# A change to a kernel

A Trainium2 kernel in raw Bass. Each change is traced through the code before it is run; then its result is given, and at the end why.

## The inputs

From the reference program:

~~~python
D_MODEL = 1024
BATCH = 1
SEQ = 512
DEPTH = 1
MEM_LEN = 256
D_MIX = D_MODEL
SSD_DIM = D_MIX // 2
SSD_HEAD_DIM = 64
SSD_HEADS = SSD_DIM // SSD_HEAD_DIM
SSD_GROUPS = 2
SSD_STATE = 64
CONV_K = 4
CHUNK = 128
SB_DIM = D_MIX - SSD_DIM
SB_HEAD_DIM = 64
SB_HEADS = SB_DIM // SB_HEAD_DIM
Q_BLOCK = 128
XA_HEADS = 4
XA_HEAD_DIM = 128
XA_DIM = XA_HEADS * XA_HEAD_DIM
D_FF = 4 * D_MODEL
EPS = 1e-5
GN = SSD_GROUPS * SSD_STATE
CONV_DIM = SSD_DIM + 2 * GN
IN_DIM = SSD_DIM + CONV_DIM + SSD_HEADS + 3 * SB_DIM
DEPTH_2 = 2
CHUNK_2 = 64
N_META = 16
N_MIXERS = 2
EPS_2 = 1e-6
GLA_HEADS = 4
GLA_KEY = D_MODEL // 2
GLA_DK = GLA_KEY // GLA_HEADS
GLA_DV = D_MODEL // GLA_HEADS
GLA_GATE_RANK = 16
GLA_TAU = 16.0
GLA_IN = 2 * GLA_KEY + 2 * D_MODEL
ATT_HEADS = 8
ATT_HEAD_DIM = D_MODEL // ATT_HEADS
KV_LATENT = 256
IDX_HEADS = 8
IDX_DIM = 64
TOPK_MAX = 256
DSA_IN = ATT_HEADS * ATT_HEAD_DIM + KV_LATENT + IDX_HEADS * IDX_DIM + IDX_DIM + IDX_HEADS
REL_BUCKETS = 32
def setup_inputs(seed=0):
    out = dict(first_inputs(seed))
    for name, value in second_inputs(seed + 1).items():
        if name != "x":
            out[name + "_2"] = value
    return out
def setup_inputs(seed=0):
    import zlib
    import numpy as np
    out = dict(_drawn_inputs(seed))
    spreads = {}
    factors = {'norm_xa_g': 8.0, 'norm_mem_g': 6.289, 'dsa_g_kv_2': 4.302}
    for name, (base, spread) in spreads.items():
        noise = np.random.default_rng([zlib.crc32(name.encode()), seed]).standard_normal(out[name].shape)
        drawn = base * np.exp(spread * noise) if base else spread * noise
        out[name] = __import__('jax').numpy.asarray(drawn.astype(out[name].dtype))
    for name, factor in factors.items():
        out[name] = (out[name] * factor).astype(out[name].dtype)
    return out
~~~

## The kernel

This version passes the check below. Parts that the changes do not touch are left out, as marked.

~~~python
from contextlib import ExitStack
import numpy as np
import concourse.bass as bass
from concourse import mybir
F32 = mybir.dt.float32
F32R = mybir.dt.float32r
ALU = mybir.AluOpType
ACT = mybir.ActivationFunctionType
AX = mybir.AxisListType
P = 128
D = 1024
KD = D // P
S1 = 512
META = 16
T2 = S1 + META
HALF = T2 // 2
# ... lines 17 to 21 left out
ATT_SCALE = 128.0 ** -0.5
# ... lines 23 to 25 left out
UNIT = 2048
# ... lines 27 to 29 left out
EPS1, EPS2 = 1e-5, 1e-6
LAYERS = [
# ... lines 32 to 37 left out
    ("ff1b", 8, 8, 2, S1, False), ("ff2b", 8, 16, 1, S1, False),
    ("a1", 1, 8, 1, T2, False), ("gq", 2, 8, 2, T2, False), ("gk", 2, 8, 5, T2, True),
# ... lines 40 to 49 stand in the diff
        self.name, self.units, self.kc, self.tpu, self.n, self.token_major = row
        self.unit0, self.tile0 = unit0, tile0
# ... lines 52 to 68 left out
def places(rows):
    out, at = {}, 0
# ... lines 71 to 76 left out
    half, exact = 16, 8
# ... lines 78 to 84 left out
def build(nc, weights, w_uk, w_uv, x_t, mem_t, meta_t, cols, consts, w_a2b, rel_t, rel_dram, out):
# ... lines 86 to 88 left out
    with ctx:
        def sb(name, shape, dt=F32, scope=ctx):
            return scope.enter_context(nc.sbuf_tensor(name, shape, dt))
# ... lines 92 to 94 left out
        def sem(name):
            if name not in sems:
                sems[name] = ctx.enter_context(nc.semaphore(name))
            return sems[name]
        h = sb("h", [P, KD, T2])
        x_hi = sb("x_hi", [P, KD, T2], F32R)
        x_lo = sb("x_lo", [P, KD, T2], F32R)
        w_raw = sb("w_raw", [P, 2, UNIT])
        w_hi = sb("w_hi", [P, 2, UNIT], F32R)
        w_lo = sb("w_lo", [P, 2, UNIT], F32R)
# ... lines 105 to 110 left out
        tmp = sb("tmp", [P, 4, T2])
        lin = [pb("lin0", [P, 2, 512]), pb("lin1", [P, 2, 512])]
        aux = pb("aux", [P, 4, 512])
        def const(name):
            return cst[:, CONSTS.index(name), :]
        def param(name, k=0, rows=P):
            return col[0:rows, col_at[name][0] + k:col_at[name][0] + k + 1]
        phase = ExitStack()
# ... lines 119 to 155 left out
        u_hi = sb("u_hi", [P, 16, T2], F32R, scope=phase)
        u_lo = sb("u_lo", [P, 16, T2], F32R, scope=phase)
# ... lines 158 to 166 left out
        g_phase = ExitStack()
        g_tok = sb("g_tok", [P, 5, S1], scope=g_phase)
# ... lines 169 to 190 stand in the diff
            name = f"{eng.engine.name}_chain"
            chains[name] = chains.get(name, 0) + 1
            ins.then_inc(sem(name), 1)
            eng.wait_ge(sem(name), chains[name])
        def half(ap):
            return ap.rearrange("p (x n) -> p x n", x=2)
        def psum_tile(slot, n):
            return lin[slot][:, :, 0:HALF] if n == T2 else lin[slot][:, 0, 0:n]
        def like_psum(ap, n):
            return half(ap) if n == T2 else ap
        def one(t, k, a, b):
            return t[:, bass.ds(k, 1), a:b].rearrange("p a n -> p (a n)")
        def wide(t, k, n):
            if n == T2:
                return t[:, bass.ds(k, 1), 0:n].rearrange("p a (x n) -> p (a x) n", x=2)
            return one(t, k, 0, n)
        def h_tile(k, n):
            return wide(h, k, n) if n == T2 else one(h, k, META, T2)
        def for_units(eng, L, body):
            if L.units >= 4 and L.units % 2 == 0 and not L.last:
                with eng.Fori(0, L.units // 2) as i:
                    body(0, i)
                    body(1, i)
            else:
                for u in range(L.units):
                    body(u % 2, u // 2)
        def split_hi(act, unit, i, tiles_before):
            s = unit % 2
            if not isinstance(tiles_before, int) or tiles_before:
# ... lines 220 to 239 stand in the diff
                if L.token_major:
                    width = UNIT // L.kc
                    starts = [0, META, META + P, META + 2 * P, META + 3 * P] if L.n == T2 else \
                        range(0, L.n, P)
                else:
                    width = P
                w = [t[:, s, :].rearrange("p (k n) -> p k n", k=L.kc) if L.kc != 6 else
                     t[:, s, 0:6 * 256].rearrange("p (k n) -> p k n", k=6) for t in (w_hi, w_lo)]
                for m in range(L.tpu):
                    slot, before, _ = L.tile(j, m, i)
                    if not isinstance(before, int) or before:
                        pe.wait_ge(sem(f"lin_taken{slot}"), before)
                    for half_n in range(2 if L.n == T2 and not L.token_major else 1):
                        for k in range(L.kc):
                            for p, (wp, xp_) in enumerate(((w[0], hi), (w[0], lo), (w[1], hi))):
                                if L.token_major:
                                    o = lin[slot][:, 0, 0:width]
                                    a, b = xp_[:, k, starts[m]:starts[m] + P], wp[:, k, 0:width]
                                else:
# ... lines 259 to 265 stand in the diff
            for_units(pe, L, unit)
        def act_evacuate(act, L, tile):
            def unit(j, i):
                next_hi(act, L, j, i)
                for m in range(L.tpu):
                    slot, _, n = L.tile(j, m, i)
                    act.wait_ge(sem("lin_done"), n + 1)
                    tile(j, i, m, slot).then_inc(sem(f"lin_taken{slot}"), 1)
# ... lines 274 to 281 stand in the diff
                for m in range(L.tpu):
# ... lines 283 to 285 left out
                    nc.vector.tensor_tensor(ht, ht, psum_tile(slot, L.n), ALU.add)\
                        .then_inc(sem(f"lin_taken{slot}"), 1)
# ... lines 288 to 292 left out
        class Norm:
            def __init__(self, name, k_tiles, n, eps, tiles, gain, hi=None, lo=None, full=None,
                         times=None, bank=0, after=None):
                self.name, self.k, self.n, self.eps = name, k_tiles, n, eps
                self.tiles, self.gain, self.hi, self.lo, self.full = tiles, gain, hi, lo, full
                self.times, self.bank, self.after = times, bank, after
                self.base = dict(norm_counts)
                for what in ("squares", "summed", "ready") + (("scaled", "hi") if full is None else ()):
                    norm_counts[what] += k_tiles
                norm_counts["root"] += 1
            def sem(self, what):
                return sem(f"norm_{what}")
            def wait(self, eng, what, n):
                eng.wait_ge(self.sem(what), self.base[what] + n)
            def sums(self):
                return aux[:, self.bank:self.bank + 2, 0:HALF] if self.n == T2 else \
                    aux[:, self.bank, 0:self.n]
        def pe_norm(pe, N):
            for k in range(N.k):
# ... lines 312 to 318 left out
                mm.then_inc(N.sem("summed"), 1)
# ... lines 320 to 335 left out
                        .then_inc(N.sem("hi"), 1)
        def dve_norm(dve, N):
# ... lines 338 to 343 left out
            for k in range(N.k):
                if N.full is not None:
                    nc.vector.scalar_tensor_tensor(N.full(k), N.tiles(k), N.gain(k), rstd[:, 0:N.n],
                                                   ALU.mult, ALU.mult).then_inc(N.sem("ready"), 1)
# ... lines 348 to 358 left out
                ins.then_inc(N.sem("scaled"), 1)
# ... lines 360 to 365 left out
        def h2(k):
            return h[:, k, :]
        def gains(name):
            return lambda k: param(name, k)
        def cols_of(t, n, first=0):
            return lambda k: t[:, first + k, 0:n]
# ... lines 372 to 383 left out
        for e in range(4):
            n_gla.append(Norm(f"n_gla{e}", 2, T2, EPS2, cols_of(go_t, T2, 2 * e),
                              lambda k, e=e: param("g_gla", 2 * e + k), cols_of(x_hi, T2, 2 * e),
                              cols_of(x_lo, T2, 2 * e), times=cols_of(r_t, T2, 2 * e), bank=2 * (e % 2),
                              after=n_gla[-1] if e else None))
# ... lines 389 to 396 stand in the diff
        def act_projections(act):
            act_evacuate(act, Z, lambda j, i, m, s: nc.scalar.activation(
                one(zs, 4 * i + 2 * j + m, 0, S1), psum_tile(s, S1), ACT.Silu))
# ... lines 400 to 403 left out
            raw, bias = lin[slot][0:8, 0, :], param("dt_bias", 0, 8)
            act.wait_ge(sem("lin_done"), n + 1)
            link(act, nc.scalar.activation(dt_row[:, 0, :], raw, ACT.Abs, bias=bias))
            nc.scalar.activation(dt_row[:, 2, :], raw, ACT.Relu, bias=bias)\
                .then_inc(sem(f"lin_taken{slot}"), 1)
# ... lines 409 to 423 left out
        def dve_projections(dve):
            dve_splits(dve, Z)
            for u in range(XBC.units):
                next_lo(dve, XBC, u % 2, u // 2)
                for m in range(2):
                    t = 2 * u + m
                    slot, before, _ = XBC.tile(u % 2, m, u // 2)
                    dve.wait_ge(sem(f"lin_taken{slot}"), before + 1)
# ... lines 432 to 469 left out
                    nc.tensor.transpose(aux[:, 1, t * P:t * P + P], conv_out[:, t, t0:t0 + P], const("ident"))
                nc.tensor.transpose(lin[1][:, 0, 0:P], conv_out[:, 4, t0:t0 + P], const("ident"))
# ... lines 472 to 561 left out
            def logits(hd, banks, only=None, stop=True):
                r, t = slice(64 * (hd % 2), 64 * (hd % 2) + 64), hd // 2
                for j in ((0, 1, 3, 2) if only is None else (only,)):
                    mm = nc.tensor.matmul(sb_bank(banks, j), k_t[r, t, P * j:P * j + P], q_t[r, t, P * j:S1],
                                          start=True, stop=stop)
                return mm
# ... lines 568 to 635 left out
            def logits(n):
                hd, t = n // 4, n % 4
                if n >= 2:
                    pe.wait_ge(sem("xa_exp"), n - 1)
                nc.tensor.matmul(aux[:, n % 2, 0:MEM], xq_t[:, hd, t * P:t * P + P], xk_t[:, hd, :],
                                 start=True, stop=True).then_inc(sem("xa_logits"), 1)
# ... lines 642 to 727 left out
        TOK = [(0, META)] + [(META + P * i, P) for i in range(4)]
# ... lines 729 to 807 left out
        def pe_gla(pe):
# ... lines 809 to 811 left out
            def new(c):
# ... lines 813 to 818 left out
                mm.then_inc(sem("gla_new"), 1)
            new(0)
            for c, (n, r0, rows) in enumerate(GCHUNK):
# ... lines 822 to 832 left out
                mm.then_inc(sem("gla_read"), 1)
        def act_gla(act):
            for c, (n, r0, rows) in enumerate(GCHUNK):
                t0 = TOK[n][0] + r0
                act.wait_ge(sem("gla_read"), c + 1)
                src = aux[:, 2 + c % 2, :].rearrange("p (f t) -> p f t", f=8)[:, :, 0:rows]
                nc.scalar.activation(go_t[:, :, t0:t0 + rows], src, ACT.Copy).then_inc(sem("gla_out"), 1)
        def dve_gla(dve):
            dve.wait_ge(sem("chunk_decay"), 1)
            for c in range(len(GCHUNK)):
# ... lines 843 to 845 left out
                for e in range(4):
                    s = gla_s[:, c % 2, e, :]
                    if c == 0:
                        ins = nc.vector.tensor_copy(s, gla_new(e))
                    else:
                        if e == 0:
                            dve.wait_ge(sem("gla_state"), 4 * c)
                        ins = nc.vector.scalar_tensor_tensor(
                            s, gla_s[:, (c - 1) % 2, e, :], chunk_decay[:, e, c:c + 1], gla_new(e),
                            ALU.mult, ALU.add)
                    ins.then_inc(sem("gla_state"), 1)
        def act_swiglu(act, L, name):
            def unit(j, i):
                next_hi(act, L, j, i)
# ... lines 860 to 869 stand in the diff
            def unit(j, i):
                next_lo(dve, L, j, i)
                t = 2 * i + j
                gate, before, _ = L.tile(j, 0, i)
# ... lines 874 to 884 stand in the diff
            for part in "ab":
                up = layer[f"up{n}{part}"]
                pe_linear(pe, up, x_hi, x_lo)
                wait_taken(pe, up)
# ... lines 889 to 894 left out
        def mlp_dve(dve, n):
            for part in "ab":
# ... lines 897 to 913 stand in the diff
            parts = ((0, HALF), (HALF, T2)) if n == 4 else ((0, KEYS[n]),)
            for x, (a, b) in enumerate(parts):
                for c in range(more):
                    o = banks[:, x, :] if n == 4 else banks
                    mm = nc.tensor.matmul(o, lhs(c), rhs(c, a, b), start=(c == 0), stop=(c == more - 1))
# ... lines 919 to 943 stand in the diff
                        act.wait_ge(sem("index_added"), step - 1)
                    b = step % 2
                    banks = lin[b][:, :, 0:HALF] if n == 4 else lin[b][:, 0, 0:KEYS[n]]
                    nc.scalar.activation(as_bank(tmp[:, b, 0:KEYS[n]], n), banks, ACT.Relu, scale=IDX_SCALE)\
                        .then_inc(sem("index_relu"), 1)
# ... lines 949 to 963 stand in the diff
                        dve.wait_ge(sem("index_added"), step)
                        ins = nc.vector.scalar_tensor_tensor(s, r, w, s, ALU.mult, ALU.add)
# ... lines 966 to 988 stand in the diff
            n_kv.wait(pe, "ready", 2)
            wait_taken(pe, AQ)
            for n, (t0, rows) in enumerate(BLOCK):
                for c in range(2):
                    at = (2 * n + c) * P
                    mm = nc.tensor.transpose(lin[at // 1024][0:rows, at % 1024 // 512, at % 512:at % 512 + P],
                                             c_t[:, c, t0:t0 + rows], const("ident"))
            mm.then_inc(sem("c_turned"), 1)
        def act_latent(act):
            act.wait_ge(sem("c_turned"), 1)
            for n, (t0, rows) in enumerate(BLOCK):
                at = 2 * n * P
                ins = nc.scalar.activation(c_tok[0:rows, n, :],
# ... lines 1002 to 1132 stand in the diff
                    return nc.scalar.activation(half(ki_t[:, :]), psum_tile(s, T2), ACT.Copy)
# ... lines 1134 to 1140 stand in the diff
            return weights[bass.ds(u, 1), :, :].rearrange("a p n -> (a p) n")
        block = ctx.enter_context(nc.Block())
        @block.sync
        def _(sp):
            sp.dma_start(h[:, :, META:T2], x_t).then_inc(sem("x_loaded"), 16)
            sp.dma_start(h[:, :, 0:META], meta_t).then_inc(sem("meta_loaded"), 16)
            sp.dma_start(cst[:, :, :], consts).then_inc(sem("consts_loaded"), 16)
            for s in range(2):
                sp.dma_start(w_raw[:, s, :], weights[s]).then_inc(sem(f"w_loaded{s}"), 16)
            with sp.Fori(1, n_units // 2) as i:
                for s in range(2):
                    sp.wait_ge(sem("w_lo_ready"), 2 * i + s - 1)
                    sp.dma_start(w_raw[:, s, :], one_unit(2 * i + s)).then_inc(sem(f"w_loaded{s}"), 16)
            if n_units % 2:
                sp.wait_ge(sem("w_lo_ready"), n_units - 2)
                sp.dma_start(w_raw[:, 0, :], weights[n_units - 1]).then_inc(sem("w_loaded0"), 16)
            n_fin2.wait(sp, "ready", 8)
            sp.dma_start(out, h[:, :, META:T2]).then_inc(sem("out_written"), 16)
            sp.wait_ge(sem("out_written"), 16)
        @block.scalar
        def _(act):
# ... lines 1162 to 1211 left out
            act.dma_start(wuk[:, :, :], w_uk).then_inc(sem("wuk_loaded"), 16)
            act.dma_start(wuv[:, :, :, :], w_uv).then_inc(sem("wuv_loaded"), 16)
            act_dsa_projections(act)
            act_index(act)
# ... lines 1216 to 1222 stand in the diff
            wait_taken(act, AOUT)
            act_norm(act, n_ffn1)
# ... lines 1225 to 1227 left out
        def _(pool):
            pool.dma_start(rel_row[:, :], rel_t).then_inc(sem("rel_loaded"), 16)
            pool.wait_ge(sem("rel_loaded"), 16)
            for s, e, b in bucket_runs()[0]:
                ins = nc.gpsimd.tensor_copy(rel_vec[:, s:e], rel_row[:, b:b + 1].broadcast_to([8, e - s]))
            ins.then_inc(sem("rel_spread"), 1)
            pool.wait_ge(sem("rel_spread"), 1)
            pool.dma_start(rel_dram, rel_vec[:, :].unsqueeze(1).broadcast_to([8, P, VEC]))\
# ... lines 1236 to 1244 stand in the diff
        def _(dve):
            nc.vector.memset(eps_t[:, 0:1], EPS1)
            nc.vector.memset(eps_t[:, 1:2], EPS2)
            nc.vector.memset(conv_in[:, :, 0:3], 0.0).then_inc(sem("started"), 1)
# ... lines 1249 to 1255 stand in the diff
            dve_stick(dve)
# ... lines 1257 to 1281 left out
            for L in (KW, QI, C_):
# ... lines 1283 to 1289 stand in the diff
            dve_norm(dve, n_ffn1)
            mlp_dve(dve, 1)
            dve_norm(dve, n_fin2)
        @block.tensor
        def _(pe):
# ... lines 1295 to 1332 left out
            n_ffn0.wait(pe, "ready", 8)
# ... lines 1334 to 1345 stand in the diff
            pe_linear(pe, AOUT, x_hi, x_lo)
            pe_norm(pe, n_ffn1)
            n_ffn1.wait(pe, "ready", 8)
# ... lines 1349 to 1377 left out
        up, down = a["ffn_w_in_2"][n], a["ffn_w_out_2"][n]
# ... lines 1379 to 1384 left out
    kw = np.zeros((D, 256), ds.dtype)
# ... lines 1386 to 1440 left out
~~~

## The check

Each version is built for the chip and then run in the instruction-level simulator with its race detector on. The run must end, and the outputs must be finite and agree with the reference within bounds. A version can fail by a data race, a semaphore race, a deadlock, NaN or inf, wrong values, a read of memory that it has not written, or a refusal by the build. The simulator fills memory that was never written with NaN and refuses most reads of bytes that still belong to an earlier tile.

## Change 1, to the kernel above

~~~diff
--- before.py
+++ after.py
@@ -40,10 +40,10 @@
     ("gv", 4, 8, 5, T2, True), ("gr", 4, 8, 2, T2, False), ("g_out", 4, 8, 2, T2, False),
     ("up0a", 16, 8, 2, T2, False), ("dn0a", 8, 16, 1, T2, False),
     ("up0b", 6, 8, 2, T2, False), ("dn0b", 4, 6, 2, T2, False),
-    ("kw", 1, 8, 2, T2, False), ("qi", 2, 8, 2, T2, False), ("c", 1, 8, 2, T2, False),
-    ("aq", 4, 8, 2, T2, False), ("a_out", 4, 8, 2, T2, False),
-    ("up1a", 16, 8, 2, T2, False), ("dn1a", 8, 16, 1, T2, False),
-    ("up1b", 6, 8, 2, T2, False), ("dn1b", 4, 6, 2, T2, False),
+    ("kw", 1, 8, 2, T2, False), ("qi", 2, 8, 2, S1, False), ("c", 1, 8, 2, T2, False),
+    ("aq", 4, 8, 2, S1, False), ("a_out", 4, 8, 2, S1, False),
+    ("up1a", 16, 8, 2, S1, False), ("dn1a", 8, 16, 1, S1, False),
+    ("up1b", 6, 8, 2, S1, False), ("dn1b", 4, 6, 2, S1, False),
 ]
 class Linear:
     def __init__(self, row, unit0, tile0):
@@ -169,22 +169,25 @@
         g_phase.close()
         go_t = sb("go_t", [P, KD, T2], scope=phase)
         phase.close()
-        ki_t = sb("ki_t", [P, T2], scope=phase)
-        wi_row = sb("wi_row", [8, T2], scope=phase)
-        wi_tok = sb("wi_tok", [P, 5, 8], scope=phase)
-        qi_t = sb("qi_t", [P, 4, T2], scope=phase)
         c_t = sb("c_t", [P, 2, T2], scope=phase)
         c_tok = sb("c_tok", [P, 5, 256], scope=phase)
         scores = sb("scores", [P, 4, T2], scope=phase)
         best = sb("best", [P, 5, 8], scope=phase)
-        aq_t = sb("aq_t", [P, KD, T2], scope=phase)
+        aq_t = sb("aq_t", [P, KD, S1], scope=phase)
         rel_bias = sb("rel_bias", [P, 2, T2], scope=phase)
         wuk = sb("wuk", [P, 8, 256], scope=phase)
         wuv = sb("wuv", [P, 2, 8, P], scope=phase)
-        q_lat = sb("q_lat", [P, 2, T2], scope=phase)
-        u_t = sb("u_t", [P, 2, T2], scope=phase)
-        p_t = sb("p_t", [P, 1808], scope=phase)
-        at_stat = sb("at_stat", [P, 5, 4], scope=phase)
+        at_stat = sb("at_stat", [P, 4, 4], scope=phase)
+        index_phase = ExitStack()
+        ki_t = sb("ki_t", [P, T2], scope=index_phase)
+        wi_row = sb("wi_row", [8, T2], scope=index_phase)
+        wi_tok = sb("wi_tok", [P, 4, 8], scope=index_phase)
+        qi_t = sb("qi_t", [P, 4, S1], scope=index_phase)
+        index_phase.close()
+        q_lat = sb("q_lat", [P, 2, 2, S1], scope=phase)
+        u_t = sb("u_t", [P, 2, S1], scope=phase)
+        p_t = sb("p_t", [P, 2, 4, S1], scope=phase)
+        p_meta_t = sb("p_meta_t", [META, 2, S1], scope=phase)
         phase.close()
         chains = {}
         def link(eng, ins):
@@ -220,20 +223,20 @@
                 act.wait_ge(sem("lin_done"), tiles_before)
             act.wait_ge(sem(f"w_loaded{s}"), 16 * (unit // 2 + 1) + 16 * i)
             nc.scalar.activation(w_hi[:, s, :], w_raw[:, s, :], ACT.Copy).then_inc(sem("w_hi_ready"), 1)
-        def split_lo(dve, unit, i):
+        def split_lo(dve, unit, i, does):
             s = unit % 2
             dve.wait_ge(sem("w_hi_ready"), unit + 1 + 2 * i)
-            nc.vector.tensor_tensor(w_lo[:, s, :], w_raw[:, s, :], w_hi[:, s, :].bitcast(F32),
-                                    ALU.subtract).then_inc(sem("w_lo_ready"), 1)
+            does.tensor_tensor(w_lo[:, s, :], w_raw[:, s, :], w_hi[:, s, :].bitcast(F32),
+                               ALU.subtract).then_inc(sem("w_lo_ready"), 1)
         def next_hi(act, L, j, i):
             if L.last and 2 * i + j == L.units - 1:
                 return
             split_hi(act, L.unit0 + j + 1, i, L.tile(j, 0, i)[2])
-        def next_lo(dve, L, j, i):
+        def next_lo(dve, L, j, i, does=nc.vector):
             if L.last and 2 * i + j == L.units - 1:
                 return
-            split_lo(dve, L.unit0 + j + 1, i)
-        def pe_linear(pe, L, hi, lo):
+            split_lo(dve, L.unit0 + j + 1, i, does)
+        def pe_linear(pe, L, hi, lo, first=0):
             def unit(j, i):
                 s = (L.unit0 + j) % 2
                 pe.wait_ge(sem("w_lo_ready"), L.unit0 + j + 1 + 2 * i)
@@ -259,7 +262,7 @@
                                     n = HALF if L.n == T2 else L.n
                                     o = lin[slot][:, half_n, 0:n]
                                     a = wp[:, k, m * P:(m + 1) * P]
-                                    b = xp_[:, k, half_n * n:half_n * n + n]
+                                    b = xp_[:, k, first + half_n * n:first + half_n * n + n]
                                 last = nc.tensor.matmul(o, a, b, start=(k == 0 and p == 0),
                                                         stop=(k == L.kc - 1 and p == 2))
                     last.then_inc(sem("lin_done"), 1)
@@ -274,8 +277,8 @@
             for_units(act, L, unit)
         def act_splits(act, L):
             for_units(act, L, lambda j, i: next_hi(act, L, j, i))
-        def dve_splits(dve, L):
-            for_units(dve, L, lambda j, i: next_lo(dve, L, j, i))
+        def dve_splits(dve, L, does=nc.vector):
+            for_units(dve, L, lambda j, i: next_lo(dve, L, j, i, does))
         def dve_residual(dve, L):
             def unit(j, i):
                 next_lo(dve, L, j, i)
@@ -389,8 +392,8 @@
         n_ffn0 = Norm("n_ffn0", 8, T2, EPS2, h2, gains("g_ffn0"), cols_of(x_hi, T2), cols_of(x_lo, T2))
         n_mix1 = Norm("n_mix1", 8, T2, EPS2, h2, gains("g_mix1"), cols_of(x_hi, T2), cols_of(x_lo, T2))
         n_kv = Norm("n_kv", 2, T2, EPS2, cols_of(c_t, T2), gains("g_kv"), full=cols_of(c_t, T2))
-        n_ffn1 = Norm("n_ffn1", 8, T2, EPS2, h2, gains("g_ffn1"), cols_of(x_hi, T2), cols_of(x_lo, T2))
-        n_fin2 = Norm("n_fin2", 8, T2, EPS2, h2, gains("g_fin2"), full=h2)
+        n_ffn1 = Norm("n_ffn1", 8, S1, EPS2, h1, gains("g_ffn1"), cols_of(x_hi, S1), cols_of(x_lo, S1))
+        n_fin2 = Norm("n_fin2", 8, S1, EPS2, h1, gains("g_fin2"), full=h1)
         def eps_col(eps):
             return eps_t[:, 0:1] if eps == EPS1 else eps_t[:, 1:2]
         Z, XBC, DT, Q, K, V = (layer[n] for n in ("z", "xbc", "dt", "q", "k", "v"))
@@ -860,10 +863,10 @@
                 t = 2 * i + j
                 gate, _, n = L.tile(j, 0, i)
                 act.wait_ge(sem("lin_done"), n + 1)
-                nc.scalar.activation(half(tmp[:, j, :]), psum_tile(gate, T2), ACT.Silu)\
+                nc.scalar.activation(like_psum(tmp[:, j, 0:L.n], L.n), psum_tile(gate, L.n), ACT.Silu)\
                     .then_inc(sem(f"lin_taken{gate}"), 1)
                 act.wait_ge(sem(f"{name}_act"), t + 1)
-                nc.scalar.activation(one(u_hi, t, 0, T2), tmp[:, 2 + j, :], ACT.Copy)\
+                nc.scalar.activation(one(u_hi, t, 0, L.n), tmp[:, 2 + j, 0:L.n], ACT.Copy)\
                     .then_inc(sem(f"{name}_hi"), 1)
             for_units(act, L, unit)
         def dve_swiglu(dve, L, name):
@@ -874,11 +877,12 @@
                 up, up_before, n = L.tile(j, 1, i)
                 dve.wait_ge(sem(f"lin_taken{gate}"), before + 1)
                 dve.wait_ge(sem("lin_done"), n + 1)
-                nc.vector.tensor_tensor(half(tmp[:, 2 + j, :]), half(tmp[:, j, :]), psum_tile(up, T2), ALU.mult)\
+                nc.vector.tensor_tensor(like_psum(tmp[:, 2 + j, 0:L.n], L.n), like_psum(tmp[:, j, 0:L.n], L.n),
+                                        psum_tile(up, L.n), ALU.mult)\
                     .then_inc(sem(f"{name}_act"), 1)
                 dve.wait_ge(sem(f"{name}_hi"), t + 1)
-                nc.vector.tensor_tensor(one(u_lo, t, 0, T2), tmp[:, 2 + j, :], one(u_hi, t, 0, T2).bitcast(F32),
-                                        ALU.subtract).then_inc(sem(f"lin_taken{up}"), 1)
+                nc.vector.tensor_tensor(one(u_lo, t, 0, L.n), tmp[:, 2 + j, 0:L.n],
+                                        one(u_hi, t, 0, L.n).bitcast(F32), ALU.subtract).then_inc(sem(f"lin_taken{up}"), 1)
                 dve.wait_ge(sem(f"lin_taken{up}"), up_before + 1)
             for_units(dve, L, unit)
         def pe_swiglu(pe, n):
@@ -897,17 +901,19 @@
                 dve_swiglu(dve, layer[f"up{n}{part}"], f"up{n}{part}")
                 dve_residual(dve, layer[f"dn{n}{part}"])
         KW, QI, C_, AQ, AOUT = (layer[n] for n in ("kw", "qi", "c", "aq", "a_out"))
+        TILES = (1, 2, 3, 4)
         KEYS = [META + P * n for n in range(5)]
         BLOCK = [(0, META)] + [(META + P * i, P) for i in range(4)]
-        PT_AT = [0, T2, 2 * T2 - META, 3 * T2 - 2 * META - P, 4 * T2 - 3 * META - 3 * P]
         VEC = T2 + P - 1
         REL0 = T2 - P
+        def queries(n):
+            return slice((n - 1) * P, n * P)
         def scores_of(n):
             return scores[:, n - 1, 0:KEYS[n]]
         def bank_of(n):
             if n == 4:
                 return aux[:, 0:2, 0:HALF]
-            return aux[0:BLOCK[n][1], n % 2, 0:KEYS[n]]
+            return aux[:, (n - 1) % 2, 0:KEYS[n]]
         def as_bank(ap, n):
             return half(ap) if n == 4 else ap
         def pe_keys_times(pe, n, lhs, rhs, more, banks):
@@ -919,25 +925,25 @@
             return mm
         def pe_index(pe):
             wait_taken(pe, C_)
-            for n, (t0, rows) in enumerate(BLOCK):
-                mm = nc.tensor.transpose(aux[0:rows, 3, 8 * n:8 * n + 8], wi_row[0:8, t0:t0 + rows],
+            for n in TILES:
+                t0, rows = BLOCK[n]
+                mm = nc.tensor.transpose(aux[:, 3, 8 * n:8 * n + 8], wi_row[0:8, t0:t0 + rows],
                                          const("ident")[0:8, 0:8])
             mm.then_inc(sem("wi_turned"), 1)
             step = 0
-            for n in (1, 2, 3, 4):
-                t0 = BLOCK[n][0]
+            for n in TILES:
                 for hd in range(8):
                     r = slice(64 * (hd % 2), 64 * (hd % 2) + 64)
                     b = step % 2
                     if step >= 2:
                         pe.wait_ge(sem("index_relu"), step - 1)
                     banks = lin[b][:, :, 0:HALF] if n == 4 else lin[b][:, 0, 0:KEYS[n]]
-                    pe_keys_times(pe, n, lambda c: qi_t[r, hd // 2, t0:t0 + P],
+                    pe_keys_times(pe, n, lambda c: qi_t[r, hd // 2, queries(n)],
                                   lambda c, a, e: ki_t[r, a:e], 1, banks).then_inc(sem("index_dot"), 1)
                     step += 1
         def act_index(act):
             step = 0
-            for n in (1, 2, 3, 4):
+            for n in TILES:
                 for hd in range(8):
                     act.wait_ge(sem("index_dot"), step + 1)
                     if step >= 2:
@@ -949,15 +955,13 @@
                     step += 1
         def dve_index(dve):
             dve.wait_ge(sem("wi_turned"), 1)
-            for n, (t0, rows) in enumerate(BLOCK):
-                ins = nc.vector.tensor_copy(wi_tok[0:rows, n, :], aux[0:rows, 3, 8 * n:8 * n + 8])
-            link(dve, ins)
+            link(dve, nc.vector.tensor_copy(wi_tok[:, :, :], aux[:, 3, 8:40].rearrange("p (n e) -> p n e", n=4)))
             step = 0
-            for n in (1, 2, 3, 4):
+            for n in TILES:
                 s = scores_of(n)
                 for hd in range(8):
                     dve.wait_ge(sem("index_relu"), step + 1)
-                    r, w = tmp[:, step % 2, 0:KEYS[n]], wi_tok[:, n, hd:hd + 1]
+                    r, w = tmp[:, step % 2, 0:KEYS[n]], wi_tok[:, n - 1, hd:hd + 1]
                     if hd == 0:
                         ins = nc.vector.tensor_scalar(s, r, w, None, ALU.mult)
                     else:
@@ -966,23 +970,23 @@
                     ins.then_inc(sem("index_added"), 1)
                     step += 1
             dve.wait_ge(sem("index_added"), step)
-            for n in (1, 2, 3, 4):
+            for n in TILES:
                 ins = nc.vector.memset(scores[0:64, n - 1, KEYS[n] - 64:KEYS[n]], TAKEN)
             ins.then_inc(sem("top_round"), 1)
         def dve_topk(dve):
             with dve.Fori(0, TOPK // 8) as i:
                 dve.wait_ge(sem("top_round"), i + 1)
                 nc.vector.memset(best[:, 4, :], 0.0)
-                for n in (1, 2, 3, 4):
+                for n in TILES:
                     ins = nc.vector.max(best[:, n - 1, :], scores_of(n))
                 ins.then_inc(sem("top_best"), 1)
                 dve.wait_ge(sem("wi_turned"), 1)
                 dve.wait_ge(sem("top_best"), i + 1)
-                for n in (1, 2, 3, 4):
+                for n in TILES:
                     ins = nc.vector.match_replace(scores_of(n), best[:, n - 1, :], scores_of(n), TAKEN)
                 ins.then_inc(sem("top_round"), 1)
             dve.wait_ge(sem("top_round"), TOPK // 8 + 1)
-            for n in (1, 2, 3, 4):
+            for n in TILES:
                 link(dve, nc.vector.tensor_scalar(scores_of(n), scores_of(n), -3.3e38, NEG, ALU.is_gt, ALU.mult))
                 link(dve, nc.vector.memset(scores[0:64, n - 1, KEYS[n] - 64:KEYS[n]], NEG))
         def pe_latent(pe):
@@ -1002,131 +1006,171 @@
                                            lin[at // 1024][0:rows, at % 1024 // 512, at % 512:at % 512 + 256],
                                            ACT.Copy)
             ins.then_inc(sem("c_tok_ready"), 1)
+        HEADS = 8
         def pe_attend(pe):
             pe.wait_ge(sem("wuk_loaded"), 16)
             pe.wait_ge(sem("wuv_loaded"), 16)
             pe.wait_ge(sem("c_tok_ready"), 1)
+            def latent_q(hd):
+                if hd:
+                    pe.wait_ge(sem("at_q_ready"), hd)
+                for c in range(2):
+                    mm = nc.tensor.matmul(lin[0][:, c, :], wuk[:, hd, c * P:c * P + P], aq_t[:, hd, :],
+                                          start=True, stop=True)
+                mm.then_inc(sem("at_q"), 1)
+            def logits(hd, n):
+                m = 4 * hd + n - 1
+                if n == 1:
+                    pe.wait_ge(sem("at_q_ready"), hd + 1)
+                if n == 3:
+                    pe.wait_ge(sem("at_logits_read"), m - 1)
+                elif m and n != 2:
+                    pe.wait_ge(sem("at_logits_read"), m)
+                pe_keys_times(pe, n, lambda c: q_lat[:, hd % 2, c, queries(n)],
+                              lambda c, a, e: c_t[:, c, a:e], 2, bank_of(n)).then_inc(sem("at_logits"), 1)
             def turned(hd, n):
-                m = 5 * hd + n
+                m = 4 * hd + n - 1
                 pe.wait_ge(sem("at_p"), m + 1)
                 if m:
                     pe.wait_ge(sem("at_pt"), m)
+                if hd and n == 1:
+                    pe.wait_ge(sem("at_meta_pt"), hd)
                 for b in range(n + 1):
                     k0, kn = BLOCK[b]
-                    o = aux[0:kn, 3, 0:BLOCK[n][1]] if b == 0 else \
-                        aux[:, 2, (b - 1) * P:b * P]
-                    mm = nc.tensor.transpose(o, tmp[0:BLOCK[n][1], n % 2, k0:k0 + kn],
-                                             const("ident")[0:BLOCK[n][1], 0:BLOCK[n][1]])
+                    o = aux[0:kn, 3, queries(n)] if b == 0 else aux[:, 2, queries(b)]
+                    mm = nc.tensor.transpose(o, tmp[:, n - 1, k0:k0 + kn], const("ident"))
                 mm.then_inc(sem("at_turned"), 1)
-            for hd in range(8):
-                if hd:
-                    pe.wait_ge(sem("at_lo"), hd)
+            def mix(hd, c):
+                if c == 0:
+                    pe.wait_ge(sem("at_meta_pt"), hd + 1)
+                    if hd:
+                        pe.wait_ge(sem("at_lo"), hd)
+                o = lin[1][:, c, :]
+                mm = nc.tensor.matmul(o, c_tok[0:META, 0, c * P:c * P + P], p_meta_t[:, hd % 2, :],
+                                      start=True, stop=False)
+                for b in TILES:
+                    q0 = (b - 1) * P
+                    mm = nc.tensor.matmul(o[:, q0:S1], c_tok[:, b, c * P:c * P + P],
+                                          p_t[:, hd % 2, b - 1, q0:S1], start=False, stop=(b == 4))
+                if c == 1:
+                    mm.then_inc(sem("at_u"), 1)
+            def output(hd):
+                pe.wait_ge(sem("at_u_ready"), hd + 1)
                 for c in range(2):
-                    for x in range(2):
-                        mm = nc.tensor.matmul(lin[c][:, x, 0:HALF], wuk[:, hd, c * P:c * P + P],
-                                              aq_t[:, hd, x * HALF:x * HALF + HALF], start=True, stop=True)
-                mm.then_inc(sem("at_q"), 1)
-                pe.wait_ge(sem("at_q_ready"), hd + 1)
-                for n in range(5):
-                    t0, rows = BLOCK[n]
-                    m = 5 * hd + n
-                    if n == 4:
-                        pe.wait_ge(sem("at_logits_read"), m)
-                    elif m >= 2:
-                        pe.wait_ge(sem("at_logits_read"), m - 1 if n > 1 else m)
-                    pe_keys_times(pe, n, lambda c: q_lat[:, c, t0:t0 + rows],
-                                  lambda c, a, e: c_t[:, c, a:e], 2, bank_of(n)).then_inc(sem("at_logits"), 1)
-                    if n:
-                        turned(hd, n - 1)
-                turned(hd, 4)
-                pe.wait_ge(sem("at_pt"), 5 * hd + 5)
-                for c in range(2):
-                    for x in range(2):
-                        first = True
-                        for b in range(5):
-                            k0, kn = BLOCK[b]
-                            q0 = max(k0, x * HALF)
-                            if q0 >= (x + 1) * HALF:
-                                continue
-                            last_b = 4 if x else 2
-                            at = PT_AT[b] + q0 - k0
-                            mm = nc.tensor.matmul(lin[c][:, x, q0 - x * HALF:HALF], c_tok[0:kn, b, c * P:c * P + P],
-                                                  p_t[0:kn, at:at + (x + 1) * HALF - q0], start=first,
-                                                  stop=(b == last_b))
-                            first = False
-                mm.then_inc(sem("at_u"), 1)
-                pe.wait_ge(sem("at_u_ready"), hd + 1)
-                for x in range(2):
-                    for c in range(2):
-                        mm = nc.tensor.matmul(lin[0][:, x, 0:HALF], wuv[:, c, hd, :],
-                                              u_t[:, c, x * HALF:x * HALF + HALF], start=(c == 0), stop=(c == 1))
+                    mm = nc.tensor.matmul(lin[1][:, 0, :], wuv[:, c, hd, :], u_t[:, c, :],
+                                          start=(c == 0), stop=(c == 1))
                 mm.then_inc(sem("at_o"), 1)
+            latent_q(0)
+            for hd in range(HEADS + 1):
+                now, before = hd < HEADS, hd > 0
+                if now:
+                    logits(hd, 1)
+                    logits(hd, 2)
+                if before:
+                    mix(hd - 1, 0)
+                if now:
+                    turned(hd, 1)
+                    logits(hd, 3)
+                if before:
+                    mix(hd - 1, 1)
+                if now:
+                    turned(hd, 2)
+                    logits(hd, 4)
+                if hd + 1 < HEADS:
+                    latent_q(hd + 1)
+                if now:
+                    turned(hd, 3)
+                if before:
+                    output(hd - 1)
+                if now:
+                    turned(hd, 4)
         def act_attend(act):
             nc.scalar.preload_act_table(ACT.Exp)
-            def p_turned(hd, n):
-                m = 5 * hd + n
-                act.wait_ge(sem("at_turned"), m + 1)
-                rows, q0 = BLOCK[n][1], BLOCK[n][0]
-                for b in range(n + 1):
-                    k0, kn = BLOCK[b]
-                    src = aux[0:kn, 3, 0:rows] if b == 0 else aux[:, 2, (b - 1) * P:b * P]
-                    at = PT_AT[b] + q0 - k0
-                    x = nc.scalar.activation(p_t[0:kn, at:at + rows], src, ACT.Copy)
-                x.then_inc(sem("at_pt"), 1)
-            for hd in range(8):
+            def latent_q(hd):
                 act.wait_ge(sem("at_q"), hd + 1)
-                for c in range(2):
-                    x = nc.scalar.activation(half(q_lat[:, c, :]), lin[c][:, :, 0:HALF], ACT.Copy)
-                x.then_inc(sem("at_q_ready"), 1)
-                for n in range(5):
-                    m = 5 * hd + n
-                    rows = BLOCK[n][1]
-                    act.wait_ge(sem("at_max"), m + 1)
-                    t, st = tmp[0:rows, n % 2, 0:KEYS[n]], at_stat[0:rows, n, :]
-                    nc.scalar.activation(t, t, ACT.Exp, bias=st[:, 1:2], accum_out=st[:, 2:3])\
-                        .then_inc(sem("at_exp"), 1)
-                    if n:
-                        p_turned(hd, n - 1)
-                p_turned(hd, 4)
-                act.wait_ge(sem("at_u"), hd + 1)
-                for c in range(2):
-                    x = nc.scalar.activation(half(u_t[:, c, :]), lin[c][:, :, 0:HALF], ACT.Copy)
-                x.then_inc(sem("at_u_ready"), 1)
-                act.wait_ge(sem("at_o"), hd + 1)
-                nc.scalar.activation(half(x_hi[:, hd, :]), lin[0][:, :, 0:HALF], ACT.Copy).then_inc(sem("at_hi"), 1)
+                if hd >= 2:
+                    act.wait_ge(sem("at_logits"), 4 * (hd - 1))
+                nc.scalar.activation(q_lat[:, hd % 2, :, :], lin[0][:, :, :], ACT.Copy)\
+                    .then_inc(sem("at_q_ready"), 1)
+            def exp(hd, n):
+                act.wait_ge(sem("at_max"), 4 * hd + n)
+                t, st = tmp[:, n - 1, 0:KEYS[n]], at_stat[:, n - 1, :]
+                nc.scalar.activation(t, t, ACT.Exp, bias=st[:, 1:2], accum_out=st[:, 2:3])\
+                    .then_inc(sem("at_exp"), 1)
+            def turned(hd, n):
+                act.wait_ge(sem("at_turned"), 4 * hd + n)
+                if hd >= 2 and n == 1:
+                    act.wait_ge(sem("at_u"), hd - 1)
+                nc.scalar.activation(p_t[:, hd % 2, 0:n, queries(n)],
+                                     aux[:, 2, 0:n * P].rearrange("p (b q) -> p b q", b=n), ACT.Copy)\
+                    .then_inc(sem("at_pt"), 1)
+                if n == 4:
+                    act.wait_ge(sem("at_pt"), 4 * hd + 4)
+                    nc.scalar.activation(p_meta_t[:, hd % 2, :], aux[0:META, 3, :], ACT.Copy)\
+                        .then_inc(sem("at_meta_pt"), 1)
+            latent_q(0)
+            for hd in range(HEADS + 1):
+                now, before = hd < HEADS, hd > 0
+                if now:
+                    exp(hd, 1)
+                    exp(hd, 2)
+                    turned(hd, 1)
+                    exp(hd, 3)
+                if before:
+                    act.wait_ge(sem("at_u"), hd)
+                    if hd >= 2:
+                        act.wait_ge(sem("at_o"), hd - 1)
+                    nc.scalar.activation(u_t[:, :, :], lin[1][:, :, :], ACT.Copy).then_inc(sem("at_u_ready"), 1)
+                if now:
+                    turned(hd, 2)
+                if hd + 1 < HEADS:
+                    latent_q(hd + 1)
+                if now:
+                    exp(hd, 4)
+                    turned(hd, 3)
+                if before:
+                    act.wait_ge(sem("at_o"), hd)
+                    nc.scalar.activation(x_hi[:, hd - 1, 0:S1], lin[1][:, 0, :], ACT.Copy).then_inc(sem("at_hi"), 1)
+                if now:
+                    turned(hd, 4)
         def dve_attend(dve):
+            def biased(hd, n):
+                m = 4 * hd + n - 1
+                t, st = tmp[:, n - 1, 0:KEYS[n]], at_stat[:, n - 1, :]
+                dve.wait_ge(sem("at_logits"), m + 1)
+                if hd:
+                    dve.wait_ge(sem("at_turned"), m - 3)
+                at = REL0 - BLOCK[n][0]
+                nc.vector.scalar_tensor_tensor(as_bank(t, n), bank_of(n), ATT_SCALE,
+                                               as_bank(rel_bias[:, hd % 2, at:at + KEYS[n]], n),
+                                               ALU.mult, ALU.add).then_inc(sem("at_logits_read"), 1)
+                dve.wait_ge(sem("at_logits_read"), m + 1)
+                link(dve, nc.vector.tensor_tensor(t, t, scores_of(n), ALU.add))
+                link(dve, nc.vector.tensor_reduce(st[:, 0:1], t, AX.X, ALU.max))
+                nc.vector.tensor_scalar(st[:, 1:2], st[:, 0:1], -1.0, None, ALU.mult)\
+                    .then_inc(sem("at_max"), 1)
             def normalized(hd, n):
-                m, rows = 5 * hd + n, BLOCK[n][1]
-                t, st = tmp[0:rows, n % 2, 0:KEYS[n]], at_stat[0:rows, n, :]
+                m = 4 * hd + n - 1
+                t, st = tmp[:, n - 1, 0:KEYS[n]], at_stat[:, n - 1, :]
                 dve.wait_ge(sem("at_exp"), m + 1)
                 link(dve, nc.vector.reciprocal(st[:, 3:4], st[:, 2:3]))
                 nc.vector.tensor_scalar(t, t, st[:, 3:4], None, ALU.mult).then_inc(sem("at_p"), 1)
-            for hd in range(8):
-                dve.wait_ge(sem(f"bias_loaded{hd % 2}"), 16 * (hd // 2 + 1))
-                for n in range(5):
-                    m, (q0, rows) = 5 * hd + n, BLOCK[n]
-                    t, st = tmp[0:rows, n % 2, 0:KEYS[n]], at_stat[0:rows, n, :]
-                    dve.wait_ge(sem("at_logits"), m + 1)
-                    if n >= 2:
-                        dve.wait_ge(sem("at_turned"), m - 1)
-                    elif hd:
-                        dve.wait_ge(sem("at_turned"), 5 * hd)
-                    bias = rel_bias[0:rows, hd % 2, REL0 - q0:REL0 - q0 + KEYS[n]]
-                    ins = nc.vector.scalar_tensor_tensor(as_bank(t, n), bank_of(n), ATT_SCALE, as_bank(bias, n),
-                                                         ALU.mult, ALU.add)
-                    ins.then_inc(sem("at_logits_read"), 1)
-                    dve.wait_ge(sem("at_logits_read"), m + 1)
-                    if n:
-                        link(dve, nc.vector.tensor_tensor(t, t, scores_of(n), ALU.add))
-                    link(dve, nc.vector.tensor_reduce(st[:, 0:1], t, AX.X, ALU.max))
-                    nc.vector.tensor_scalar(st[:, 1:2], st[:, 0:1], -1.0, None, ALU.mult)\
-                        .then_inc(sem("at_max"), 1)
-                    if n:
-                        normalized(hd, n - 1)
-                normalized(hd, 4)
-                dve.wait_ge(sem("at_hi"), hd + 1)
-                nc.vector.tensor_tensor(half(x_lo[:, hd, :]), lin[0][:, :, 0:HALF],
-                                        half(x_hi[:, hd, :]).bitcast(F32), ALU.subtract).then_inc(sem("at_lo"), 1)
+            for hd in range(HEADS + 1):
+                if hd < HEADS:
+                    dve.wait_ge(sem(f"bias_loaded{hd % 2}"), 16 * (hd // 2 + 1))
+                    biased(hd, 1)
+                    biased(hd, 2)
+                    normalized(hd, 1)
+                    biased(hd, 3)
+                    normalized(hd, 2)
+                    normalized(hd, 3)
+                    biased(hd, 4)
+                    normalized(hd, 4)
+                if hd:
+                    dve.wait_ge(sem("at_hi"), hd)
+                    nc.vector.tensor_tensor(x_lo[:, hd - 1, 0:S1], lin[1][:, 0, :],
+                                            x_hi[:, hd - 1, 0:S1].bitcast(F32), ALU.subtract)\
+                        .then_inc(sem("at_lo"), 1)
         def act_dsa_projections(act):
             def kw_tile(j, i, m, s):
                 if m == 0:
@@ -1134,7 +1178,7 @@
                 return nc.scalar.activation(half(wi_row[:, :]), lin[s][0:8, :, 0:HALF], ACT.Copy, scale=W_IDX_SCALE)
             act_evacuate(act, KW, kw_tile)
             act_evacuate(act, QI, lambda j, i, m, s: nc.scalar.activation(
-                wide(qi_t, 4 * i + 2 * j + m, T2), psum_tile(s, T2), ACT.Copy))
+                qi_t[:, 4 * i + 2 * j + m, :], psum_tile(s, S1), ACT.Copy))
             act_evacuate(act, C_, lambda j, i, m, s: nc.scalar.activation(
                 half(c_t[:, m, :]), psum_tile(s, T2), ACT.Copy))
         def one_unit(u):
@@ -1216,7 +1260,7 @@
             act.wait_ge(sem("index_added"), 32)
             act_norm(act, n_kv)
             act_evacuate(act, AQ, lambda j, i, m, s: nc.scalar.activation(
-                wide(aq_t, 4 * i + 2 * j + m, T2), psum_tile(s, T2), ACT.Copy))
+                one(aq_t, 4 * i + 2 * j + m, 0, S1), psum_tile(s, S1), ACT.Copy))
             act_latent(act)
             act_attend(act)
             act_splits(act, AOUT)
@@ -1236,9 +1280,10 @@
                 .then_inc(sem("rel_kept"), 16)
             pool.wait_ge(sem("rel_kept"), 16)
             wait_taken(pool, layer["dn0b"])
+            dve_splits(pool, AQ, nc.gpsimd)
             for hd in range(8):
                 if hd >= 2:
-                    pool.wait_ge(sem("at_logits_read"), 5 * (hd - 1))
+                    pool.wait_ge(sem("at_logits_read"), 4 * (hd - 1))
                 shifted = bass.AP(tensor=rel_dram.tensor, offset=hd * P * VEC + P - 1, ap=[[VEC - 1, P], [1, T2]])
                 pool.dma_start(rel_bias[:, hd % 2, :], shifted).then_inc(sem(f"bias_loaded{hd % 2}"), 16)
         @block.vector
@@ -1249,7 +1294,7 @@
             dve.wait_ge(sem("cols_loaded"), 16)
             dve.wait_ge(sem("consts_loaded"), 16)
             dve_norm(dve, n_mix)
-            split_lo(dve, 0, 0)
+            split_lo(dve, 0, 0, nc.vector)
             dve_projections(dve)
             dve_ssd(dve)
             dve_norm(dve, n_ssd)
@@ -1283,7 +1328,6 @@
                 dve_splits(dve, L)
             dve_index(dve)
             dve_norm(dve, n_kv)
-            dve_splits(dve, AQ)
             dve_topk(dve)
             dve_attend(dve)
             dve_residual(dve, AOUT)
@@ -1334,12 +1378,13 @@
             pe_swiglu(pe, 0)
             pe_norm(pe, n_mix1)
             n_mix1.wait(pe, "ready", 8)
-            for L in (KW, QI, C_):
-                pe_linear(pe, L, x_hi, x_lo)
+            pe_linear(pe, KW, x_hi, x_lo)
+            pe_linear(pe, QI, x_hi, x_lo, first=META)
+            pe_linear(pe, C_, x_hi, x_lo)
             pe_index(pe)
             pe_norm(pe, n_kv)
             pe.wait_ge(sem("index_relu"), 32)
-            pe_linear(pe, AQ, x_hi, x_lo)
+            pe_linear(pe, AQ, x_hi, x_lo, first=META)
             pe_latent(pe)
             pe_attend(pe)
             pe.wait_ge(sem("at_lo"), 8)
~~~

### Trace

1. The diff in order, without judgement.
- Layer table: `qi`, `aq`, `a_out`, `up1*`, `dn1*` go from T2=528 to S1=512 columns.
- Buffers: `index_phase` holds `ki_t`, `wi_row`, `wi_tok`, `qi_t`. `q_lat`, `u_t`, `p_t` come after its close. `p_meta_t` is new and `at_stat` has 4 rows.
- `split_lo`/`next_lo`/`dve_splits` gain `does`. `pe_linear` gains `first`.
- `n_ffn1`, `n_fin2` use S1 and `h1`. Swiglu takes widths from `L.n`.
- Index: four tiles, `aux` bank 3 columns 8:40.
- Attention: the meta query tile is dropped, and heads are software-pipelined over `lin[0]`, `lin[1]`, `aux` and the `at_*` semaphores.
- ACT evacuations of QI and AQ are narrowed.
- Pool runs the AQ splits, and its bias wait becomes `4 * (hd - 1)`.
- DVE loses `dve_splits(dve, AQ)`. PE uses `first=META` for QI and AQ.

2. Widths. QI and AQ read `xp_[:, k, 16:528]`, 512 real tokens, one bank. KW and C_ stay at 528, so meta keys remain. Attention writes `x_hi[:, hd, 0:S1]`, and AOUT reads with `first=0`. The output DMA takes only `h[:, :, META:T2]`, so skipping meta queries in the last layer costs nothing. `h1` and the residual's `ht` are in left-out lines; `h_tile` selects META:T2 for S1. The widths agree.

3. SBUF layout, phase offsets in bytes: `c_t` 0, `c_tok` 4224, `scores` 9344, `best` 17792, `aq_t` 17952, `rel_bias` 34336, `wuk` 38560, `wuv` 46752, `at_stat` 54944, index part 55008 to 67552. `q_lat` restarts at 55008, `u_t` at 63200, `p_t` at 67296, `p_meta_t` at 83680, end 87776. The old end was 84048. Growth is 3728 bytes; the full total cannot be formed. Can `q_lat` overwrite live index data? PE reads `qi_t`/`ki_t` until `index_dot` 32, and DVE reads `wi_tok` until `index_added` 32. ACT passes `act.wait_ge(sem("index_added"), 32)` before AQ. The reuse is ordered.

4. Index. `aux[:, 3, 8:40]` is written for n=1..4 at 8n, and the copy maps n-1 to slot n-1, as `wi_tok[:, n - 1, hd:hd + 1]` reads it. Every copied byte is written.

5. Logit banks. n=1 uses `aux` bank 0, n=2 bank 1, n=3 bank 0, n=4 both. Head 0: n=3 (m=2) waits read 1; n=4 waits 3. Head 3: n=1 waits 12, clearing both banks before the unwaited n=2; n=3 waits 13; n=4 waits 15. Head 7: 28, 29, 31. Each covers the previous reader of its bank.

6. Query slots. ACT writes `q_lat[:, hd % 2]`; for hd=2 it waits `at_logits` 4, all of head 0. Hd=7 waits 24, through head 5. PE refills `lin[0]` after `at_q_ready >= hd`. Closed.

7. Transposes. Bank 2 is rewritten only after `at_pt >= m`. Bank 3 collects four 128-column pieces on partitions 0:16; ACT reads it only after `turned(hd,4)`, and the next head waits `at_meta_pt >= hd`. `p_t` slot hd%2 waits `at_u >= hd-1`: head 2 waits 1, head 7 waits 6. Slot b-1, columns `q0:S1`, is exactly what blocks b..4 write, so `mix` reads no unwritten byte. `p_meta_t` is copied whole, 16 partitions by 512.

8. Mix banks. `mix(hd,0)` waits `at_lo >= hd`, freeing `lin[1]` bank 0; bank 1's last reader is the `u_t` copy, observed through `at_u_ready` before `output`. The meta matmul starts all 512 columns, later ones have `start=False`, so each column adds onto set bits. The Trainium skill's PSUM page states that a matmul without `first_mm` adds where the bit is set. ACT's `u_t` copy and DVE's lo subtraction on bank 0 are separated by `output` and the next `mix`.

9. `tmp` and statistics. `biased(hd,n)` waits `at_turned` at m-3, which is tile n of the previous head: head 1 tile 1 waits 1, head 7 tile 4 waits 28. The old exponent and statistic reads precede that count. Same-engine reads use `link` or the `at_logits_read` wait.

10. Deadlock. At head h, PE reaches `logits(h,3)` after DVE read tile 1. ACT's u copy follows `mix(h-1,1)`. `latent_q(h+1)` on PE follows `logits(h,4)`, needing only DVE's tile 3. Only then does ACT reach `exp(h,4)`, which DVE needs after `biased(h,4)`. `output(h-1)` needs `at_u_ready` h, already issued by ACT; `turned(h,4)` follows `normalized(h,4)`. DVE's lo for head h-1 waits `at_hi`, which precedes ACT's `turned(h,4)`. At h=8 only mix, copy, output, hi and lo remain, with counts 8. No cycle.

11. Split handed to Pool. The operands are all in SBUF, legal for GpSimd. `w_lo_ready` now has two producers. Can Pool's first increment, for unit A+1 (A = `AQ.unit0`), precede DVE's for unit A? ACT makes w_hi of A+1 only after `index_added` 32, which DVE raises after splitting A. Ordered.

12. The other handover. Pool's last split is unit B = `AOUT.unit0`; DVE's next is B+1. The load of B+1 waits only `w_lo_ready >= B`, and `w_hi` of B+1 waits AQ's `lin_done`, whose matmuls do not need unit B. Neither orders Pool's last increment. What remains is Pool's bias DMA for head 0, queued behind that subtraction and awaited by DVE through `bias_loaded0` before `dve_attend`. The skill's PSUM page calls the GpSimd queue strict FIFO, yet its GPSIMD page warns that cores are not held back between Pool instructions. So this order rests on the queue more than on a completion wait. DVE has 16 top-k rounds of work and eight heads between them, so on any real schedule Pool is long done. A strict detector might object to `w_lo_ready`.

13. Bias slot reuse: head 2's DMA waits `at_logits_read` 4, head 7's 24, all readers of head hd-2. Pool's earlier splits need no bias, so no cycle arises.

14. Weighing. Banks, slots, counts and values close. The riskiest new access is Pool's last `w_lo` split with its `w_lo_ready` increment, closed only by the FIFO position before the bias DMA and DVE's `bias_loaded` wait. A semaphore race there is the one possible failure; none is certain on every schedule. A pass is expected, with substantial doubt.

Verdict before the run: it passes the check (chance of passing: 58 in 100).

### Result

The version failed with a semaphore race.

~~~text
SemaphoreRace: DVE (I-4398) increments semaphore 105:w_lo_ready from 116 to 117 and is not ordered after SP (I-10867)'s wait for it >= 116, which can be met by Pool (I-2207) (incremented it to 116) and also by this update: on hardware the wait may pass after either.
~~~

## Trying a fix

Step 12 found this: Pool's last split of `dve_splits(pool, AQ, nc.gpsimd)` raises `w_lo_ready` to 116, so `AOUT.unit0` is 115; DVE's next raises it to 117, unordered after it. DVE needs a wait for 116 before `AOUT`'s splits, which serves both SP's wait and PE's.

~~~diff
--- before.py
+++ after.py
@@ -1331,4 +1331,5 @@
             dve_topk(dve)
             dve_attend(dve)
+            dve.wait_ge(sem("w_lo_ready"), AOUT.unit0 + 1)
             dve_residual(dve, AOUT)
             dve_norm(dve, n_ffn1)
~~~

DVE's increment to 117 then follows Pool's to 116, so a wait for 116 cannot be met by it instead. Pool's four splits need only ACT's `w_hi` copies from the AQ stage, so the new wait closes no cycle. The handover from 112 to 113 stays ordered through `index_added`. The remaining risk is a fault in the narrowed last feed-forward or final norm, whose code is partly left out. Chance of passing: 84 in 100.

The patched version passed the check.

The run confirms the missing order between Pool's last increment and DVE's next; the patched version was not run on a chip. The added wait cures the fault and gives up only a first DVE split for `AOUT` ahead of Pool's last one. The forecast's "need only ACT's `w_hi` copies" is too narrow: `wait_taken(pool, layer["dn0b"])` and Pool's earlier waits stand in front, all met by then.

## Why change 1 failed

An increment that a wait did not count is safe if it is ordered after that wait or after the increments that the wait counted; the message's "is not ordered after" points at this rule. Before the change DVE made every increment, in order. Harm on a chip is unclear: the Trainium skill says consecutive Pool instructions are no barrier between cores, but Pool queues head 0's bias DMA behind its last split, and DVE waits for that DMA and works through eight heads before its next increment.

The trace in hindsight. Step 12 reached the place and step 14 ranked it as the one possible failure, but the forecast still expected a pass. Step 12 found that "Neither orders Pool's last increment", then let "on any real schedule Pool is long done" stand for an order. Elapsed work is not an edge, and the check looks for edges.

It also examined only the load of unit 116, with its wait for 115. It never took SP's next wait, `sp.wait_ge(sem("w_lo_ready"), 2 * i + s - 1)` for unit 117, which asks for 116. A load let through too early there would refill `w_raw[:, 1, :]`, which Pool's split of unit 115 reads. The `bias_loaded0` wait reports a DMA issued after that split; it does not report the split's completion, so step 14's "closed only by the FIFO position" closes nothing.

Step 11 is sound for the first handover: `index_added` orders DVE's earlier increment before Pool's first.

To carry over. When a counting semaphore's increments pass from one engine to another, list every wait near the handover value and require a completion edge to the new producer's first increment, from the old producer's last one or from those waits. Queue position before a DMA, or much work in between, is not such an edge.
